# A change to a kernel

A Trainium2 kernel in raw Bass. Each change is traced through the code before it is run; then its result is given, and at the end why.

## The inputs

From the reference program:

~~~python
D_MODEL = 1024
BATCH = 1
SEQ = 256
DEPTH = 2
HEAD_DIM = 64
MOBA_HEADS = 8
MOBA_BLOCK = 256
MOBA_TOPK = 3
SB_HEADS = 8
MLA_HEADS = 8
MLA_Q_LORA = 256
MLA_KV_LORA = 128
MLA_NOPE = 64
MLA_ROPE = 32
MLA_V = 64
MLA_QK = MLA_NOPE + MLA_ROPE
ROPE_THETA = 500000.0
PARTIAL_ROT = HEAD_DIM // 4
Q_BLOCK = 128
D_FF = 2816
N_BRANCH = 3
BRANCH_W = 512
N_SUB = 3
EPS = 1e-6
MOBA_W = MOBA_HEADS * HEAD_DIM
SB_W = SB_HEADS * HEAD_DIM
SPLIT_1 = 3 * MOBA_W
SPLIT_2 = SPLIT_1 + 3 * SB_W
SPLIT_3 = SPLIT_2 + MLA_Q_LORA
SPLIT_4 = SPLIT_3 + MLA_KV_LORA
SPLIT_5 = SPLIT_4 + MLA_ROPE
N_IN = SPLIT_5 + N_BRANCH * D_MODEL
CHUNK = 64
N_MIXERS = 2
N_LAYERS_A = (DEPTH + 1) // 2
N_LAYERS_B = DEPTH // 2
A_HEADS = 8
A_HEAD_DIM = 64
A_V_DIM = 2 * A_HEAD_DIM
T5_BUCKETS = 32
T5_MAX_DIST = 1024
B_HEADS = 16
B_HEAD_DIM = D_MODEL // B_HEADS
LEFT_CHUNKS = 8
BAND = (LEFT_CHUNKS + 1) * CHUNK
MAX_REL = 256
N_EXPERTS = 16
N_GROUPS = 4
E_PER_GROUP = N_EXPERTS // N_GROUPS
TOPK_GROUPS = 1
def setup_inputs(seed=0):
    out = dict(first_inputs(seed))
    for name, value in second_inputs(seed + 1).items():
        if name != "x":
            out[name + "_2"] = value
    return out
def setup_inputs(seed=0):
    import zlib
    import numpy as np
    out = dict(_drawn_inputs(seed))
    spreads = {}
    factors = {'mla_q_norm': 3.23,
     'ada_b_2': 4.241,
     'norm_mix_g_2': 8.0,
     'norm_ffn_g_2': 3.979,
     't5_bias_2': 3.646,
     'a_q_gain_2': 8.0,
     'a_k_gain_2': 8.0,
     'a_lambda_2': 3.836,
     'a_subln_g_2': 8.0,
     'b_q_gain_2': 8.0,
     'b_k_gain_2': 8.0,
     'b_rel_bias_2': 8.0}
    for name, (base, spread) in spreads.items():
        noise = np.random.default_rng([zlib.crc32(name.encode()), seed]).standard_normal(out[name].shape)
        drawn = base * np.exp(spread * noise) if base else spread * noise
        out[name] = __import__('jax').numpy.asarray(drawn.astype(out[name].dtype))
    for name, factor in factors.items():
        out[name] = (out[name] * factor).astype(out[name].dtype)
    return out
~~~

## The kernel

This version passes the check below. Parts that the changes do not touch are left out, as marked.

~~~python
from contextlib import ExitStack
import math
import numpy as np
import concourse.bass as bass
from concourse import mybir
F32 = mybir.dt.float32
F32R = mybir.dt.float32r
ACT = mybir.ActivationFunctionType
ALU = mybir.AluOpType
AX = mybir.AxisListType.X
P = 128
S = 256
NT = S // P
D = 1024
KT = D // P
DEPTH = 2
FF = 2816
HD = 64
# ... lines 19 to 24 left out
EXP, EF = 16, 512
GROUPS = 4
# ... lines 27 to 29 left out
BLK = 256
CW = 2048
SLOTS = 64
# ... lines 33 to 43 stand in the diff
MOE_BLOCKS = EXP * EF // BLK
PROJ_W = 6 * 512 + QL + KVL + ROPE
MQ, MK = 1536, 2304
# ... lines 47 to 70 left out
    at = {}
    def use(*what):
        at[what] = len(at)
# ... lines 74 to 90 left out
        self.turns = {s: [] for s in range(slots)}
# ... lines 92 to 105 left out
        return dict(n=16, u=len(self.tr_at) + 2, th=4, tf=2 + (4 if y else 0), req=4 + y, src=4 + y, sq=4 + y, po=3, hu=9, fo=3,
                    sc=16, mx=16, pr=16, ov=self.slots)
# ... lines 108 to 117 left out
for _name, _w in (("ident", P), ("ones", P), ("tri", P), ("before", P), ("slots", P), ("twin", SLOTS), ("causal", 384), ("strict", 384),
                  ("cos_p", NT * 8), ("sin_p", NT * 8), ("cos_m", NT * 16), ("sin_m", NT * 16),
                  ("rank", NT * EXP), ("grank", NT * GROUPS)):
    CONST[_name] = (_at, _at + _w)
    _at += _w
# ... lines 123 to 129 stand in the diff
N_VEC = _at
def make_plan():
    steps = []
    for l in range(DEPTH):
        steps += [("norm", 3 * l), ("ffn", 3 * l, FFN_BLOCKS, None), ("resid", 3 * l)]
# ... lines 135 to 142 left out
    at = dict.fromkeys(kinds, 0)
    plan = []
    for step in steps:
        plan.append((step, dict(at)))
        kind = step[0]
        uses = {
            "norm": dict(u=4, th=4, tf=4, req=NT, src=1),
            "mixer": dict(n=MIX_CHUNKS, u=len(MIX_TR), th=8, tf=2, req=1, src=1, sc=24, mx=16, pr=24, ov=24, st=8, mg=4,
                          po=6, hu=MIX_HALVES, fo=len(MIX_BLOCKS)),
            "out": dict(n=4, u=2, tf=2),
            "route": dict(u=3, th=1), "heads": (DIFF if step[1] == "a" else BAND).counts() if kind == "heads" else {},
            "backT": dict(u=4, th=4),
# ... lines 155 to 161 stand in the diff
            used = dict(req=NT if step[1] < 6 else 0)
        else:
            used = uses[kind]
        for name, c in used.items():
# ... lines 166 to 193 left out
MOE_TR = moe_events()
MOE_TURNS = 2 + len(MOE_TR)
def moe_up_at(n0, e, j):
# ... lines 197 to 210 stand in the diff
    unit_base = {k: FIRST_UNITS + FFN_UNITS * i for i, (k, _) in enumerate(dense_steps)}
    assert FIRST_UNITS + FFN_UNITS * len(dense_steps) == UNITS and FFN_BLOCKS == FFN_UNITS + 2
    assert block_order(FFN_BLOCKS)[0] == 2
    with ExitStack() as ctx:
        def sb(name, shape, dt=F32):
            return ctx.enter_context(nc.sbuf_tensor(name, shape, dt))
        def sem(name):
            return ctx.enter_context(nc.semaphore(name))
# ... lines 219 to 230 left out
        proj = sb("proj", [P, NT, PROJ_W])
# ... lines 232 to 240 left out
        qk = sb("qk", [P, 16, S])
# ... lines 242 to 244 left out
        hid_hi = yT_hi[:, 0:2, :].rearrange("p a s -> p (a s)")
        hid_lo = yT_lo[:, 0:2, :].rearrange("p a s -> p (a s)")
        tf_at = nc.sbuf_base
        tf = sb("tf", [P, 2, 512])
        prob = sb("prob", [P, 2, 384])
        soft_p = sb("soft_p", [P, 2, 384])
        mv = sb("mv", [P, NT, 512])
        z_mix = sb("z_mix", [P, NT, D])
        probT = pair[:].rearrange("p a t c -> p a (t c)")[:, :, 0:384]
# ... lines 254 to 267 stand in the diff
        nmax = sb("nmax", [P, 2, 2])
        rsum = sb("rsum", [P, 2, 2])
        rinv = sb("rinv", [P, 2, 2])
        lam = sb("lam", [P, 4 * HD])
        lam_s = sb("lam_s", [P, 4])
        rw = sb("rw", [P, KT * EXP])
        rw_hi = sb("rw_hi", [P, KT * EXP], F32R)
# ... lines 275 to 282 left out
        acc = ctx.enter_context(nc.psum_tensor("acc", [P, 4, 512], F32))
        gu = ctx.enter_context(nc.psum_tensor("gu", [P, 2, 512], F32))
        tr = ctx.enter_context(nc.psum_tensor("tr", [P, 2, 512], F32))
        h_banks = [acc[:, j, :] for j in range(4)] + [gu[:, j, :] for j in range(2)]
        landed = [sem(f"landed{i}") for i in range(STAGES)]
# ... lines 288 to 290 left out
        tr_full = sem("tr_full")
        tr_free = sem("tr_free")
# ... lines 293 to 320 left out
        bias_ld = [sem("bias_ld0"), sem("bias_ld1")]
        vec_ld = sem("vec_ld")
        ld = sem("ld")
# ... lines 324 to 335 stand in the diff
        count_ready = sem("count_ready")
        pick_ready = sem("pick_ready")
        both_ready = sem("both_ready")
        rwhi_ready = sem("rwhi_ready")
        rw_ready = sem("rw_ready")
        lam_dot = sem("lam_dot")
        lam_exp = sem("lam_exp")
        mh_ready = sem("mh_ready")
        st_out = sem("st_out")
        N_LD = 5
# ... lines 346 to 349 left out
        ident, ones, tri = cst("ident"), cst("ones"), cst("tri")
        block = ctx.enter_context(nc.Block())
        @block.sync
        def _(sp):
            def chunk(n, i=0, rounds=1):
                if not isinstance(i, int) or n >= STAGES:
                    sp.wait_ge(chunk_ready, n + 1 - STAGES + STAGES * rounds * i)
                at = bass.ds(n + STAGES * rounds * i, 1)
                sp.dma_start(stage[:, n % STAGES, :], wstream[at].rearrange("a p c -> (a p) c")).then_inc(
                    landed[n % STAGES], 16)
            def ada_slice(unit, q, i=0):
                m = SLICES * unit + q
                if not isinstance(i, int) or m >= SLICES:
                    sp.wait_ge(slice_sum, m + 1 - SLICES + 2 * SLICES * i)
                at = bass.ds(m + 2 * SLICES * i, 1)
                sp.dma_start(ada_stage[:, q, :], ada_stream[at].rearrange("a p c -> (a p) c")).then_inc(
                    ada_landed[q], 16)
            def stream(n, end):
                turns = (end - n) // STAGES
                if turns > 1:
                    with sp.Fori(0, turns) as i:
                        for s in range(STAGES):
                            chunk(n + s, i)
# ... lines 373 to 384 stand in the diff
                    sp.wait_ge(x_ready, NT * k)
                    for q in range(SLICES):
                        ada_slice(unit_base[k], q)
                stream(n0 + 8, n0 + 12)
                with sp.Fori(0, (FFN_UNITS - 1) // 2) as i:
# ... lines 390 to 396 left out
            sp.wait_ge(x_ready, NT * NSUB)
# ... lines 398 to 400 left out
        def _(pool):
# ... lines 402 to 426 left out
        def _(act):
            ups = 0
            def hi(n, i=0, rounds=1):
                act.wait_ge(landed[n % STAGES], 16 * (n // STAGES + 1) + 16 * rounds * i)
                act.wait_ge(pe_used, n + 1 + STAGES * rounds * i)
                act.activation(w_hi[:, n % PARTS, :], stage[:, n % STAGES, :], ACT.Copy).then_inc(hi_ready, 1)
            def ahead(n):
                if n < n_chunks:
                    hi(n)
                    hi(n + 1)
            def own(ins):
                nonlocal ups
# ... lines 439 to 452 stand in the diff
            act.activation(lam_s[:, 2:4], lam_s[:, 0:2], ACT.Exp).then_inc(lam_exp, 1)
            def squares(b, srcs):
                for i, (src, width) in enumerate(srcs):
                    ins = act.activation(tok[:, i % 2, 0:width], src, ACT.Square, scale=width ** -0.5,
                                         accum_out=ss[:, i:i + 1])
                    if i < len(srcs) - 1:
                        own(ins)
                ins.then_inc(rs_req, 1)
            def mean_square(b, t, src, at):
                if b["req"] + t:
                    act.wait_ge(rs_req, b["req"] + t)
                act.activation(pair[:].rearrange("p a t c -> p (a t c)"), src, ACT.Square, scale=D ** -0.5,
                               accum_out=ss[:, at:at + 1]).then_inc(rs_req, 1)
            def take_hi(b, rounds, dst, plain, width=512):
                for r in range(rounds):
                    if plain:
                        act.wait_ge(tr_full, b["u"] + r + 1)
                        src = tr[:, (b["u"] + r) % 2, :]
                    else:
                        act.wait_ge(tf_ready, b["tf"] + r + 1)
                        src = tf[:, (b["tf"] + r) % 2, :]
# ... lines 474 to 483 stand in the diff
                        act.wait_ge(hid_ready, g0 + g + 2 * i)
                    act.activation(pair[:, 0], gu[:, :, 0:BLK], ACT.Silu).then_inc(sg_ready, 1)
# ... lines 486 to 492 stand in the diff
                def block_(g, i=0):
                    hi(n0 + 3 * g - 1, i)
# ... lines 495 to 501 stand in the diff
                    block_(1 + peeled, i)
# ... lines 503 to 509 stand in the diff
                def copy_both(e, j):
                    act.wait_ge(chunk_ready, moe_up_at(n0, e, j) + 2)
                    act.activation(both[:, j, :], gu[:, j, :], ACT.Copy).then_inc(both_ready, 1)
                def silu(e):
                    u = u0 + MOE_TR["turn", e]
                    act.wait_ge(tr_full, u + 1)
                    act.activation(sgT[:], tr[:, u % 2, 0:4 * SLOTS], ACT.Silu).then_inc(sg_ready, 2)
                def y_high(e, h):
# ... lines 518 to 520 left out
                    act.wait_ge(tr_full, u + 1)
                    act.activation(y_parts[h][0][:], tr[:, u % 2, :], ACT.Copy,
                                   scale=slot_w[:, q % 2, e % 4:e % 4 + 1]).then_inc(th_ready, 1)
# ... lines 524 to 532 left out
                act.nop().then_inc(hi_ready, 3 * MOE_BLOCKS)
                ahead(n0 + 3 * MOE_BLOCKS)
            def moe_dense(b):
                n0, g0, u0 = b["n"], b["hid"], b["u"] + 2
                def silu(g, i=0):
# ... lines 538 to 540 left out
                    act.activation(pair[:, 0], gu[:, :, 0:BLK], ACT.Silu).then_inc(sg_ready, 1)
                def turn_hi(g, i=0):
                    act.wait_ge(tr_full, u0 + g + 1 + 2 * i)
                    dst = yT_hi[:, 2 * (g % 2):2 * (g % 2) + 2, :].rearrange("p a s -> p (a s)")
                    act.activation(dst, tr[:, (u0 + g) % 2, :], ACT.Copy).then_inc(th_ready, 1)
# ... lines 546 to 567 left out
            def heads(b, hd):
# ... lines 569 to 572 left out
                def used(c):
# ... lines 574 to 578 left out
                def square(i):
                    if i >= 2:
                        act.wait_ge(rs_req, b["req"] + i - 1)
                    if i < 4:
                        at, scale = 1024 * (i % 2) + 512 * (i // 2), HD ** -0.5
                    else:
                        act.wait_ge(o_free, b["ov"] + 4 * (i - 3))
                        at, scale = 512 * (i - 4), 128 ** -0.5
                    act.activation(tok[:, :, 512 * (i % 2):512 * (i % 2) + 512], proj[:, :, at:at + 512], ACT.Square,
                                   scale=scale).then_inc(sq_ready, 1)
# ... lines 589 to 592 left out
                def weights(a):
                    act.wait_ge(m_ready, b["mx"] + a + 1)
                    for q, (lo, w) in enumerate(((0, 128), (128, 256))):
                        ins = act.activation(prob[:, a % 2, lo:lo + w], prob[:, a % 2, lo:lo + w], ACT.Exp,
                                             bias=nmax[:, a % 2, q:q + 1], accum_out=rsum[:, a % 2, q:q + 1])
# ... lines 598 to 659 left out
            def mixer(b, l):
# ... lines 661 to 708 left out
                def weights(s_):
                    act.wait_ge(m_ready, b["mx"] + s_ + 1)
                    for q, (lo, w) in enumerate(((0, 128), (128, 256))):
                        ins = act.activation(prob[:, s_ % 2, lo:lo + w], prob[:, s_ % 2, lo:lo + w], ACT.Exp,
                                             bias=nmax[:, s_ % 2, q:q + 1], accum_out=rsum[:, s_ % 2, q:q + 1])
# ... lines 714 to 767 left out
            for step, b in plan:
                kind = step[0]
                if kind == "norm":
                    k = step[1]
                    for t in range(NT):
                        act.wait_ge(x_ready, NT * (k - 1) + t + 1) if k else act.wait_ge(ld, 16 * N_LD)
# ... lines 774 to 780 stand in the diff
                    most = act.value_load(fullest_i[0:1, 0:1], min_val=0, max_val=S)
                    with act.If(most <= SLOTS):
                        moe(b, l)
                    with act.Else():
                        moe_dense(b)
                        act.nop().then_inc(both_ready, 2 * EXP)
# ... lines 787 to 800 left out
                elif kind == "route":
                    act.wait_ge(tr_full, b["u"] + 1)
                    act.activation(tf[0:EXP, 0, 0:S], tr[0:EXP, b["u"] % 2, 0:S], ACT.Exp, scale=-1.0).then_inc(th_ready, 1)
                    for j in range(8):
                        act.wait_ge(h_full, 8 * step[1] + j + 1)
                        part, t, half = j // 4, j // 2 % 2, j % 2
                        act.activation((h_hi, h_lo)[part][:, t, half * 512:(half + 1) * 512], h_banks[j % 6],
                                       ACT.Copy).then_inc(h_ready, 1)
        @block.vector
        def _(dve):
            ups = 0
            turn, per_turn = 0, 0
            def own(ins):
                nonlocal ups
                ups += 1
                ins.then_inc(dve_up, 1)
                dve.wait_ge(dve_up, ups + per_turn * turn)
            def lo(n, i=0, rounds=1):
                dve.wait_ge(hi_ready, n + 1 + STAGES * rounds * i)
                dve.tensor_tensor(w_lo[:, n % PARTS, :], stage[:, n % STAGES, :], w_hi[:, n % PARTS, :].bitcast(F32),
                                  ALU.subtract).then_inc(chunk_ready, 1)
            def ahead(n):
                if n < n_chunks:
                    lo(n)
                    lo(n + 1)
            def flat(ap):
                return ap.rearrange("p a b -> p (a b)")
            def take_lo(b, rounds, dst_hi, dst_lo, cols=None, width=(512, 512, 512, 512)):
                def rest(r):
                    dve.wait_ge(th_ready, b["th"] + r + 1)
# ... lines 831 to 835 left out
                for r in range(rounds):
                    if cols:
                        dve.wait_ge(tr_full, b["u"] + r + 1)
                        if r >= 2:
                            dve.wait_ge(tr_free, b["u"] + r + 1)
                        for a in range(width[r] // S):
                            c0, c1, op1 = cols(2 * r + a)
                            ins = dve.tensor_scalar(tf[:, (b["tf"] + r) % 2, a * S:(a + 1) * S],
                                                    tr[:, (b["u"] + r) % 2, a * S:(a + 1) * S], c0, c1, ALU.mult, op1)
                        ins.then_inc(tf_ready, 1)
                        if r:
                            rest(r - 1)
                    else:
# ... lines 849 to 897 stand in the diff
                dve.tensor_tensor(rw_lo[:], rw[:], rw_hi[:].bitcast(F32), ALU.subtract).then_inc(rw_ready, 1)
                lam4 = lam[:].rearrange("p (a b e) -> p a b e", a=2, b=2)
                dots = rope_t[:, 0, :].rearrange("p (a e) -> p a e", a=2)
                own(dve.tensor_tensor(dots, lam4[:, :, 0, :], lam4[:, :, 1, :], ALU.mult))
                dve.tensor_reduce(lam_s[:, 0:2], dots, AX, ALU.add).then_inc(lam_dot, 1)
# ... lines 903 to 925 stand in the diff
                else:
                    own(ins)
            def ffn(b, k, nb):
# ... lines 929 to 955 stand in the diff
                    silu(g - 1, i)
                    add(2)
                    lo(n0 + 3 * g, i)
                    add(3)
# ... lines 960 to 979 stand in the diff
                u0 = b["u"] + 2
                def select(q):
                    places = cst("slots")[:, 0:SLOTS].unsqueeze(1).to_broadcast([P, 2, SLOTS])
# ... lines 983 to 987 left out
                def take(what, dst):
                    u = u0 + MOE_TR[what]
                    dve.wait_ge(tr_full, u + 1)
                    dve.tensor_copy(dst, tr[:, u % 2, 0:dst.shape[-1]]).then_inc(tr_free, 1)
                def gathered(q, i):
                    take(("g", q, i), flat(got[q % 2][:, 2 * i:2 * i + 2, :]))
                def extra(e):
                    for what in moe_extra(e):
# ... lines 996 to 999 left out
                        elif what[0] == "pick":
                            _, q, x = what
# ... lines 1002 to 1004 left out
                def hidden(e):
                    u = u0 + MOE_TR["turn", e]
                    dve.wait_ge(sg_ready, b["hid"] + 2 * (e + 1))
                    dve.tensor_tensor(hidT[:], sgT[:], tr[:, u % 2, 4 * SLOTS:8 * SLOTS], ALU.mult).then_inc(tr_free, 1)
                def y_low(e, h):
                    u, q = u0 + MOE_TR["y", e, h], e // 4
                    dve.wait_ge(th_ready, th0 + 2 * e + h + 1)
                    dve.scalar_tensor_tensor(y_parts[h][1][:], tr[:, u % 2, :], slot_w[:, q % 2, e % 4:e % 4 + 1],
                                             y_parts[h][0][:].bitcast(F32), ALU.mult, ALU.subtract).then_inc(tr_free, 1)
# ... lines 1014 to 1126 left out
                    dve.tensor_copy(probT[:, s_ % 2, :], turned("turn", s_)[:, 0:384]).then_inc(tr_free, 1)
# ... lines 1128 to 1376 left out
            for step, b in plan:
# ... lines 1378 to 1434 left out
                elif kind == "route":
# ... lines 1436 to 1438 left out
                    pairs = rt[:, 7, :]
# ... lines 1440 to 1491 left out
        def _(pe):
# ... lines 1493 to 1500 left out
            def columns(n, dst, k0, kts, first, last, width=512, src=(hT_hi, hT_lo), i=0, pitch=512):
# ... lines 1502 to 1522 left out
            def turn(u, srcs, i=0, per=0, scaled=None):
                if scaled is None:
                    pe.wait_ge(tr_free, u + 1 + per * i)
                else:
                    pe.wait_ge(tf_ready, scaled)
                for j, src in enumerate(srcs):
                    rows_ = src.shape[-1]
                    ins = pe.transpose(tr[0:rows_, u % 2, j * P:(j + 1) * P], src, ident)
                ins.then_inc(tr_full, 1)
            def gate_row(b, u, tf0=None):
                tf0 = b["tf"] if tf0 is None else tf0
                for r in range(2):
                    pe.wait_ge(tf_ready, tf0 + r + 1)
                    pe.wait_ge(tr_free, u + r + 1)
                    pe.matmul(tr[:, (u + r) % 2, :], ones, tf[:, (tf0 + r) % 2, :], start=True,
                              stop=True).then_inc(tr_full, 1)
# ... lines 1539 to 1545 stand in the diff
                    columns(n, lambda t: gu[:, t, :], 4 * half, 4, half == 0, half == 1, i=i)
# ... lines 1547 to 1584 stand in the diff
                u0 = b["u"] + 2
                def bank(what):
                    u = u0 + MOE_TR[what]
                    pe.wait_ge(tr_free, u + 1)
                    return tr[:, u % 2, :]
                def taken(what):
                    pe.wait_ge(tr_free, u0 + MOE_TR[what] + 1 + 2)
                def gather(q, i):
# ... lines 1593 to 1599 left out
                    ins.then_inc(tr_full, 1)
                def extra(e):
                    for what in moe_extra(e):
                        if what[0] == "g":
                            gather(*what[1:])
                        elif what[0] == "pick":
# ... lines 1606 to 1609 left out
                            ins.then_inc(tr_full, 1)
                        else:
# ... lines 1612 to 1617 left out
                            ins.then_inc(tr_full, 1)
# ... lines 1619 to 1738 left out
                def u_of(*what):
                    return b["u"] + hd.tr_at[what]
# ... lines 1741 to 1852 left out
            def mixer(b, l):
                n0, f0, o0 = b["n"], b["fo"], b["ov"]
                c0 = 6 * 512
                def u_of(*what):
                    return b["u"] + MIX_TR[what]
# ... lines 1858 to 2014 left out
                copied("yT", 1, 1)
                for s_ in range(SLOT_HEADS, len(MIX_FILL)):
# ... lines 2017 to 2031 stand in the diff
                    pe.wait_ge(src_ready, b["src"] + 1)
                    for r in range(4):
                        u = b["u"] + r
                        pe.wait_ge(tf_ready, b["tf"] + r - 1) if r >= 2 else pe.wait_ge(tr_free, u + 1)
# ... lines 2036 to 2038 left out
                        ins.then_inc(tr_full, 1)
                elif kind == "ffn" and not step[3]:
                    ffn(b, step[2], step[1])
                elif kind == "ffn":
# ... lines 2043 to 2047 left out
                    with pe.Else():
                        moe_dense(b)
                        pe.wait_ge(tr_full, b["u"] + 2 + MOE_BLOCKS)
                        pe.nop().then_inc(tr_full, MOE_TURNS - MOE_BLOCKS - 2)
# ... lines 2052 to 2098 left out
def constants():
    c = np.zeros((P, N_CONST), np.float32)
    def put(name, v):
        c[:, CONST[name][0]:CONST[name][1]] = np.asarray(v, np.float32).reshape(P, -1)
    r = np.arange(P)
    put("ident", np.eye(P))
    put("ones", np.ones((P, P)))
    put("tri", (r[:, None] >= r[None, :]))
    put("before", (r[:, None] < r[None, :]))
    put("slots", np.tile(r, (P, 1)))
    put("twin", np.concatenate([np.eye(SLOTS), np.eye(SLOTS)], 0))
    keep = r[None, :] <= r[:, None]
    put("causal", np.where(np.concatenate([keep, np.ones((P, P), bool), keep], 1), 0.0, -BIG))
    keep = r[:, None] < r[None, :]
    put("strict", np.where(np.concatenate([keep, np.ones((P, P), bool), keep], 1), 0.0, -BIG))
    for name, rot in (("p", ROT), ("m", ROPE)):
        inv = np.power(np.float32(THETA), -np.arange(0, rot, 2, dtype=np.float32) / np.float32(rot)).astype(np.float32)
        ang = np.arange(S, dtype=np.float32)[:, None] * inv[None, :]
        for f, fn in (("cos", np.cos), ("sin", np.sin)):
            put(f"{f}_{name}", fn(ang).astype(np.float32).reshape(NT, P, rot // 2).transpose(1, 0, 2))
    put("rank", np.tile(np.arange(EXP, 0, -1), (P, NT)))
    put("grank", np.tile(np.arange(GROUPS, 0, -1), (P, NT)))
    return c
# ... lines 2122 to 2131 left out
def weight_stream(a):
    n_chunks = make_plan()[-1][1]["n"]
    w = np.zeros((n_chunks, P, CW), np.float32)
    at = 0
    def tiles(m, kt, width):
        return m.reshape(kt, P, width).transpose(1, 0, 2)
    def add(block, pitch=None):
        nonlocal at
        kt, width = block.shape[1], block.shape[2]
        pitch = pitch or width
        w[at].reshape(P, CW)[:, :kt * pitch].reshape(P, kt, pitch)[:, :, :width] = block
        at += 1
    def ffn(blocks):
        held = None
        for g, u, d in blocks:
            for half in range(2):
                r = slice(512 * half, 512 * half + 512)
                add(np.concatenate([tiles(g[r], 4, BLK), tiles(u[r], 4, BLK)], 2))
            if held is not None:
                add(held)
            held = tiles(d, 2, D)
        add(held)
# ... lines 2154 to 2156 left out
    def col_blocks(m, width=512):
        for half in range(2):
            add(tiles(m[512 * half:512 * half + 512], 4, width), 512)
    for l in range(DEPTH):
        dense_ffn(l, 0)
        w_in = a["mix_w_in"][l]
        def columns(c, part, width=512):
# ... lines 2164 to 2172 left out
        for what in MIX_FILL:
            if what[0] == "J":
                columns(512 * what[1], what[2])
            elif what[0] == "G":
                _, n, half, part = what
                columns(PROJ_W + n * D + half * 512, part)
            else:
                _, n, half = what
# ... lines 2181 to 2184 left out
    for l, which in enumerate("ab"):
# ... lines 2186 to 2189 left out
        for e in range(EXP + 1):
            for j in range(2):
                if e < EXP:
                    for half in range(2):
                        r, c = slice(512 * half, 512 * half + 512), slice(BLK * j, BLK * j + BLK)
                        add(np.concatenate([tiles(a["moe_w_gate_2"][l, e][r, c], 4, BLK),
                                            tiles(a["moe_w_up_2"][l, e][r, c], 4, BLK)], 2))
                if e and j == 0:
                    for half in range(2):
                        add(tiles(a["moe_w_down_2"][l, e - 1][:, 512 * half:512 * half + 512], 4, 512))
    assert at == n_chunks, (at, n_chunks)
# ... lines 2201 to 2215 stand in the diff
    put("post", a["norm_post"])
    put("q_norm", a["mla_q_norm"])
    put("kv_norm", a["mla_kv_norm"])
    for name, src in (("a_q", "a_q_gain_2"), ("a_k", "a_k_gain_2"), ("b_q", "b_q_gain_2"), ("b_k", "b_k_gain_2")):
        put(name, np.tile(a[src][0], 2))
    put("subln", a["a_subln_g_2"])
    return v
def kernel(**inputs):
    import concourse.bacc as _bacc
    from concourse.bass_utils import run_bass_kernel_spmd as _run
    a = {k: np.asarray(v) for k, v in inputs.items()}
# ... lines 2227 to 2233 stand in the diff
    }
    arrays = {k: np.ascontiguousarray(v) for k, v in arrays.items()}
    nc = _bacc.Bacc("TRN2", target_bir_lowering=False, num_devices=1, dynamic_dma_scratch_size=1024)
# ... lines 2237 to 2241 left out
~~~

## The check

Each version is built for the chip and then run in the instruction-level simulator with its race detector on. The run must end, and the outputs must be finite and agree with the reference within bounds. A version can fail by a data race, a semaphore race, a deadlock, NaN or inf, wrong values, a read of memory that it has not written, or a refusal by the build. The simulator fills memory that was never written with NaN and refuses most reads of bytes that still belong to an earlier tile.

## Change 1, to the kernel above

~~~diff
--- before.py
+++ after.py
@@ -33,11 +33,11 @@
 STAGES = 6
 PARTS = 3
 NVEC = DEPTH * 9 + DEPTH * 6
-UW = 768
-UC = UW // P
-UNITS = NVEC * D // UW
-FIRST_UNITS = 3 * D // UW
-SLICES = 4
+SLICES = 3
+UC = 2 * SLICES
+UNITS = NVEC * KT // UC
+FIRST_UNITS = 3 * KT // UC
+NORM_SLICES = KT
 FFN_UNITS = 9
 NSUB = DEPTH * 3 + DEPTH * 2
 FFN_BLOCKS = FF // BLK
@@ -123,7 +123,7 @@
 N_CONST = _at
 VEC = {}
 _at = 0
-for _name, _w in (("c", KT), ("c_2", KT), ("ada_b", NVEC * KT), ("pre", NSUB * KT), ("post", DEPTH * 3 * KT),
+for _name, _w in (("ada_b", NVEC * KT), ("pre", NSUB * KT), ("post", DEPTH * 3 * KT),
                   ("q_norm", DEPTH * 2), ("kv_norm", DEPTH), ("a_q", 1), ("a_k", 1), ("subln", 1), ("b_q", 1), ("b_k", 1)):
     VEC[_name] = (_at, _at + _w)
     _at += _w
@@ -155,7 +155,7 @@
         }
         if kind == "ffn":
             nb = step[2]
-            used = dict(n=3 * nb, u=nb + 2 + (0 if step[3] else FFN_UNITS), th=nb, tf=2, hid=nb)
+            used = dict(n=3 * nb, u=nb + 2, th=nb, tf=2, hid=nb)
             if step[3]:
                 used.update(u=MOE_TURNS)
         elif kind == "resid":
@@ -197,14 +197,12 @@
     return n0 + 2 * j if e == 0 else n0 + 6 * e - 2 + 4 * j
 def moe_down_at(n0, e, h):
     return n0 + 6 * e + (6 if e < EXP - 1 else 4) + h
-def ffn_order(start, units):
-    if not units:
-        return (lambda g: start + 2 + g), None, 2
-    return (lambda g: start + 2 + (g if g < 2 else 2 * g - 2)), (lambda g: start + 2 + 2 * g - 1), 4
+def hidden_turn(start, g):
+    return start + (g if g < 2 else g + 2)
 def block_order(nb):
     peeled = 1 if nb % 2 == 0 else 2
     return peeled, (nb - 1 - peeled) // 2
-def build(nc, wstream, ada_stream, xin, const_in, vec_in, bgate_in, lam_in, rbias_in, t5_in, rel_in, rw_in, out):
+def build(nc, wstream, ada_stream, c_in, xin, const_in, vec_in, bgate_in, lam_in, rbias_in, t5_in, rel_in, rw_in, out):
     plan = make_plan()
     n_chunks = plan[-1][1]["n"]
     dense_steps = [(step[1], b["n"]) for step, b in plan if step[0] == "ffn" and not step[3]]
@@ -254,14 +252,11 @@
         bias_in = proj[:, :, 3072:3456]
         rope_t = soft_p[:].rearrange("p a c -> p (a c)")[:, 0:512].rearrange("p (i w) -> p i w", i=4)
         both = pair[:].rearrange("p a t c -> p a (t c)")
-        ada_stage = proj[:].rearrange("p t c -> p (t c)")[:, 0:SLICES * 2 * UW].rearrange("p (q c) -> p q c", q=SLICES)
-        ada_acc = qk[:, 0:6, :].rearrange("p a s -> p (a s)").rearrange("p (b c) -> p b c", b=2)
+        ada_stage = proj[:].rearrange("p t c -> p (t c)")[:, 0:SLICES * 2 * D].rearrange("p (q c) -> p q c", q=SLICES)
         const = sb("const", [P, N_CONST])
         vec = sb("vec", [P, N_VEC])
         mod = sb("mod", [P, NVEC, KT])
-        c_act = sb("c_act", [P, 2 * KT])
-        c_unit = sb("c_unit", [P, UNITS, KT])
-        c_tmp = sb("c_tmp", [P, 2 * KT])
+        c_row = sb("c_row", [P, D])
         ss = sb("ss", [P, 64])
         rs = sb("rs", [P, 64])
         mhalf = sb("mhalf", [P, 64])
@@ -324,12 +319,12 @@
         act_up = sem("act_up")
         dve_up = sem("dve_up")
         pool_up = sem("pool_up")
-        c_exp = sem("c_exp")
+        c_ld = sem("c_ld")
+        c_ready = sem("c_ready")
         ada_landed = [sem(f"ada_landed{q}") for q in range(SLICES)]
-        half_sum = sem("half_sum")
         slice_sum = sem("slice_sum")
         sq_ready = sem("sq_ready")
-        ada_sum = sem("ada_sum")
+        ada_done = sem("ada_done")
         h_full = sem("h_full")
         h_ready = sem("h_ready")
         sent_ready = sem("sent_ready")
@@ -373,12 +368,12 @@
                     n += turns * STAGES
                 for m in range(n, end):
                     chunk(m)
-            for unit in range(FIRST_UNITS + 1):
-                for q in range(SLICES):
-                    ada_slice(unit, q)
-                    if unit >= FIRST_UNITS - 1 and q % 4 < 3:
-                        chunk(3 * (unit - FIRST_UNITS + 1) + q)
-            n = STAGES
+            n = 0
+            for m in range((FIRST_UNITS + 1) * SLICES):
+                ada_slice(m // SLICES, m % SLICES)
+                if m >= NORM_SLICES - 3 and n < 8:
+                    chunk(n)
+                    n += 1
             for k, n0 in dense_steps:
                 stream(n, n0 + 8)
                 if k:
@@ -439,14 +434,15 @@
                 ups += 1
                 ins.then_inc(act_up, 1)
                 act.wait_ge(act_up, ups)
+            act.dma_start(z_mix[:, 0, :], c_in[0].partition_broadcast(P)).then_inc(c_ld, 16)
             act.dma_start(vec[:], vec_in).then_inc(vec_ld, 16)
             act.dma_start(const[:], const_in).then_inc(ld, 16)
             act.dma_start(x[:], xin.rearrange("(t p) d -> p t d", p=P)).then_inc(ld, 16)
             act.dma_start(rw[:], rw_in).then_inc(ld, 16)
             act.dma_start(rbias[:], rbias_in.partition_broadcast(P)).then_inc(ld, 16)
             act.dma_start(lam[:], lam_in.partition_broadcast(P)).then_inc(ld, 16)
-            act.wait_ge(vec_ld, 16)
-            act.activation(c_tmp[:], vec[:, 0:2 * KT], ACT.Exp, scale=-1.0).then_inc(c_exp, 1)
+            act.wait_ge(c_ld, 16)
+            act.activation(c_row[:], z_mix[:, 0, :], ACT.Silu).then_inc(c_ready, 1)
             act.wait_ge(ld, 16 * N_LD)
             act.activation(rw_hi[:], rw[:], ACT.Copy).then_inc(rwhi_ready, 1)
             act.wait_ge(lam_dot, 1)
@@ -474,10 +470,14 @@
                     w = width[r] if isinstance(width, tuple) else width
                     d = dst[:, 2 * r:2 * r + w // S, :].rearrange("p a s -> p (a s)")
                     act.activation(d, src[:, 0:w], ACT.Copy).then_inc(th_ready, 1)
-            def ffn(b, nb, units):
+            def ffn(b, nb, k):
                 peeled, turns = block_order(nb)
                 n0, g0 = b["n"], b["hid"]
-                u_of, _, per_turn = ffn_order(b["u"], units)
+                if k == 2:
+                    act.dma_start(z_mix[:, 0, :], c_in[1].partition_broadcast(P)).then_inc(c_ld, 16)
+                if k == 3:
+                    act.wait_ge(c_ld, 32)
+                    act.activation(z_mix[:, 1, :], z_mix[:, 0, :], ACT.Silu).then_inc(c_ready, 1)
                 def silu(g, i=0):
                     act.wait_ge(pe_used, n_b(g) + 1 + PARTS + STAGES * i)
                     if not isinstance(i, int) or g >= 1:
@@ -486,7 +486,7 @@
                 def n_b(g):
                     return n0 + 1 if g == 0 else n0 + 3 * g
                 def turn_hi(g, u, i=0):
-                    act.wait_ge(tr_full, u + 1 + per_turn * i)
+                    act.wait_ge(tr_full, u + 1 + 2 * i)
                     if not isinstance(i, int) or g >= 1:
                         act.wait_ge(pe_used, n0 + 3 * g + 1 + 1 + PARTS + STAGES * i)
                     act.activation(hid_hi, tr[:, u % 2, :], ACT.Copy).then_inc(th_ready, 1)
@@ -495,7 +495,7 @@
                     silu(g - 1, i)
                     hi(n0 + 3 * g, i)
                     hi(n0 + 3 * g + 1, i)
-                    turn_hi(g - 1, u_of(g - 1), i)
+                    turn_hi(g - 1, hidden_turn(b["u"], g - 1), i)
                 for g in range(1, 1 + peeled):
                     block_(g)
                 with act.Fori(0, turns) as i:
@@ -503,7 +503,7 @@
                     block_(2 + peeled, i)
                 silu(nb - 1)
                 hi(n0 + 3 * nb - 1)
-                turn_hi(nb - 1, u_of(nb - 1))
+                turn_hi(nb - 1, hidden_turn(b["u"], nb - 1))
                 ahead(n0 + 3 * nb)
             def moe(b, l):
                 n0, u0 = b["n"], b["u"] + 2
@@ -774,7 +774,7 @@
                         mean_square(b, t, x[:, t, :], t)
                     take_hi(b, 4, hT_hi, False)
                 elif kind == "ffn" and not step[3]:
-                    ffn(b, step[2], True)
+                    ffn(b, step[2], step[1])
                 elif kind == "ffn":
                     l = (step[1] - 3 * DEPTH) // 2
                     act.wait_ge(count_ready, l + 1)
@@ -849,49 +849,42 @@
                         rest(r)
                 if cols:
                     rest(rounds - 1)
-            def gate_row(b, k, u, between=None, tf0=None):
-                dve.wait_ge(tr_free, u + 2)
-                tf0 = b["tf"] if tf0 is None else tf0
+            def gate_factors(k, tf0):
                 for r in range(2):
                     for j in range(4):
                         ins = dve.tensor_scalar(tf[:, (tf0 + r) % 2, j * P:(j + 1) * P], ident,
                                                 mod[:, 3 * k + 2, 4 * r + j:4 * r + j + 1], None, ALU.mult)
                     ins.then_inc(tf_ready, 1)
-                if between:
-                    between()
+            def gate_copies(u):
                 for r in range(2):
                     dve.wait_ge(tr_full, u + r + 1)
                     dve.tensor_copy(tok[:, 0, r * 512:(r + 1) * 512], tr[:, (u + r) % 2, :]).then_inc(tr_free, 1)
+            def gate_row(b, k, u, between=None, tf0=None):
+                dve.wait_ge(tr_free, u + 2)
+                gate_factors(k, b["tf"] if tf0 is None else tf0)
+                if between:
+                    between()
+                gate_copies(u)
             dve.nop().then_inc(tr_free, 2)
-            dve.wait_ge(vec_ld, 16)
-            dve.wait_ge(c_exp, 1)
-            own(dve.tensor_scalar(c_tmp[:], c_tmp[:], 1.0, None, ALU.add))
-            own(dve.reciprocal(c_tmp[:], c_tmp[:]))
-            own(dve.tensor_tensor(c_act[:], c_tmp[:], vec[:, 0:2 * KT], ALU.mult))
-            split_at = DEPTH * 9 * D // UW
-            for u_from, u_to, c0 in ((0, split_at, 0), (split_at, UNITS, KT)):
-                ins = dve.tensor_copy(c_unit[:, u_from:u_to, :],
-                                      c_act[:, c0:c0 + KT].unsqueeze(1).to_broadcast([P, u_to - u_from, KT]))
-            own(ins)
-            mod_flat, c_flat = flat(mod[:]), flat(c_unit[:])
+            mod_flat = flat(mod[:])
             mods = mod[:].rearrange("p (k v) c -> p k v c", v=3)
-            def ada_add(unit, k, i=0):
+            def ada_column(unit, k, i=0):
                 q, j = k // 2, k % 2
-                m, total = SLICES * unit + q, ada_acc[:, unit % 2, :]
                 if j == 0:
                     dve.wait_ge(ada_landed[q], 16 * (unit + 1) + 32 * i)
-                w = ada_stage[:, q, j * UW:(j + 1) * UW]
-                at = KT * unit + k
-                c = c_flat[:, at:at + 1] if isinstance(i, int) else c_flat[:, bass.ds(at + 2 * KT * i, 1)]
+                w, at = ada_stage[:, q, j * D:(j + 1) * D], UC * unit + k
+                dst = mod_flat[:, at:at + 1] if isinstance(i, int) else mod_flat[:, bass.ds(at + 2 * UC * i, 1)]
+                ins = dve.scalar_tensor_tensor(w, w, 1.0, c_row[:], ALU.mult, ALU.mult, accum_out=dst)
                 if j:
-                    dve.wait_ge(half_sum, m + 1 + 2 * SLICES * i)
-                elif not isinstance(i, int) or m:
-                    dve.wait_ge(slice_sum, m + 2 * SLICES * i)
-                if k == 0:
-                    ins = dve.tensor_scalar(total, w, c, None, ALU.mult)
+                    ins.then_inc(slice_sum, 1)
+            def ada_bias(at, width, i=0):
+                dve.wait_ge(slice_sum, (at + width) // 2 + 2 * SLICES * i)
+                base = VEC["ada_b"][0] + at
+                if isinstance(i, int):
+                    dst, bias = mod_flat[:, at:at + width], vec[:, base:base + width]
                 else:
-                    ins = dve.scalar_tensor_tensor(total, w, c, total, ALU.mult, ALU.add)
-                ins.then_inc(slice_sum if j else half_sum, 1)
+                    dst, bias = mod_flat[:, bass.ds(at + 2 * UC * i, width)], vec[:, bass.ds(base + 2 * UC * i, width)]
+                dve.tensor_tensor(dst, dst, bias, ALU.add).then_inc(ada_done, 1)
             def side_constants():
                 dve.wait_ge(ld, 16 * N_LD)
                 dve.wait_ge(rwhi_ready, 1)
@@ -903,23 +896,28 @@
                 dve.wait_ge(lam_exp, 1)
                 own(dve.tensor_tensor(lam_s[:, 0:1], lam_s[:, 3:4], lam_s[:, 2:3], ALU.subtract))
                 own(dve.tensor_scalar(lam_s[:, 0:1], lam_s[:, 0:1], -0.2, None, ALU.add))
-            for unit in range(FIRST_UNITS):
-                dve.wait_ge(ada_sum, unit + 1)
-                for k in range(KT):
-                    ada_add(unit, k)
-                if unit == 0:
-                    side_constants()
-            dve.wait_ge(ada_sum, FIRST_UNITS + 2)
-            n_first = FIRST_UNITS * UC
-            own(dve.tensor_tensor(mod_flat[:, 0:n_first], acc[:, 0, 0:n_first],
-                                  vec[:, VEC["ada_b"][0]:VEC["ada_b"][0] + n_first], ALU.add))
-            ahead(0)
+            dve.wait_ge(c_ready, 1)
+            for m in range(NORM_SLICES):
+                if m == NORM_SLICES - 1:
+                    lo(0)
+                for j in range(2):
+                    ada_column(m // SLICES, 2 * (m % SLICES) + j)
+            dve.wait_ge(vec_ld, 16)
+            ada_bias(0, 2 * NORM_SLICES)
+            dve.wait_ge(ld, 16 * N_LD)
+            def late_gate():
+                ada_bias(2 * NORM_SLICES, KT)
+                dve.wait_ge(ada_done, 2)
+                gate = mods[:, 0, 2, :]
+                own(dve.scalar_tensor_tensor(gate, gate, 1.0, vec[:, VEC["post"][0]:VEC["post"][0] + KT], ALU.add, ALU.mult))
+                own(dve.tensor_scalar(gate, gate, 0.5, None, ALU.mult))
             def factors(k):
                 scale, gate = mods[:, k, 1, :], mods[:, k, 2, :]
                 def gain(name):
                     return vec[:, VEC[name][0] + k * KT:VEC[name][0] + (k + 1) * KT]
+                dve.wait_ge(ada_done, 2 + 4 * k if k else 1)
                 ins = dve.scalar_tensor_tensor(scale, scale, 1.0, gain("pre"), ALU.add, ALU.mult)
-                if k < 6:
+                if 0 < k < 6:
                     own(dve.scalar_tensor_tensor(gate, gate, 1.0, gain("post"), ALU.add, ALU.mult))
                     if k % 3 != 1:
                         own(dve.tensor_scalar(gate, gate, 0.5, None, ALU.mult))
@@ -929,27 +927,24 @@
                 peeled, turns = block_order(nb)
                 n0, g0, th0 = b["n"], b["hid"], b["th"]
                 sg, hid = pair[:, 0], pair[:, 1]
-                u_of, u_unit, per_turn_u = ffn_order(b["u"], True)
                 def silu(g, i=0):
                     dve.wait_ge(sg_ready, g0 + g + 1 + 2 * i)
                     dve.tensor_tensor(hid, sg, gu[:, :, BLK:2 * BLK], ALU.mult).then_inc(hid_ready, 1)
                 def turn_lo(g, i=0):
                     dve.wait_ge(th_ready, th0 + g + 1 + 2 * i)
-                    dve.tensor_tensor(hid_lo, tr[:, u_of(g) % 2, :], hid_hi.bitcast(F32),
+                    dve.tensor_tensor(hid_lo, tr[:, hidden_turn(b["u"], g) % 2, :], hid_hi.bitcast(F32),
                                       ALU.subtract).then_inc(tr_free, 1)
-                def take_unit(g, i=0):
-                    at = UC * (unit_base[k] + g - 2)
-                    dve.wait_ge(tr_full, u_unit(g) + 1 + per_turn_u * i)
-                    if isinstance(i, int):
-                        dst, bias = mod_flat[:, at:at + UC], vec[:, VEC["ada_b"][0] + at:VEC["ada_b"][0] + at + UC]
-                    else:
-                        dst = mod_flat[:, bass.ds(at + 2 * UC * i, UC)]
-                        bias = vec[:, bass.ds(VEC["ada_b"][0] + at + 2 * UC * i, UC)]
-                    dve.tensor_tensor(dst, tr[:, u_unit(g) % 2, 0:UC], bias, ALU.add).then_inc(tr_free, 1)
                 def block_(g, i=0):
-                    def add(*tiles):
-                        for c in tiles if g >= 2 else ():
-                            ada_add(unit_base[k] + g - 2, c, i)
+                    def add(*columns):
+                        for c in columns:
+                            if g >= 2:
+                                ada_column(unit_base[k] + g - 2, c, i)
+                            elif k == 0:
+                                at = 2 * NORM_SLICES + c
+                                ada_column(at // UC, at % UC)
+                    if g == 2:
+                        dve.wait_ge(tr_free, b["u"] + 2)
+                        gate_factors(k, b["tf"])
                     add(0)
                     lo(n0 + 3 * g - 1, i)
                     add(1)
@@ -960,20 +955,33 @@
                     lo(n0 + 3 * g + 1, i)
                     add(4)
                     turn_lo(g - 1, i)
+                    if g == 2:
+                        gate_copies(b["u"] + 2)
                     add(5)
-                    if g >= 3:
-                        take_unit(g - 1, i)
-                    add(6, 7)
-                gate_row(b, k, b["u"])
-                for g in range(1, 1 + peeled):
+                    if g >= 2:
+                        ada_bias(UC * (unit_base[k] + g - 2), UC, i)
+                    elif k == 0:
+                        add(6, 7)
+                        late_gate()
+                if k == 0:
+                    lo(1)
+                    side_constants()
+                first, pairs = 1 + peeled, turns
+                for g in range(1, first):
                     block_(g)
-                with dve.Fori(0, turns) as i:
-                    block_(1 + peeled, i)
-                    block_(2 + peeled, i)
+                if k == 3:
+                    block_(first)
+                    dve.wait_ge(c_ready, 2)
+                    own(dve.tensor_copy(c_row[:], z_mix[:, 1, :]))
+                    first, pairs = first + 1, turns - 1
+                with dve.Fori(0, pairs) as i:
+                    block_(first, i)
+                    block_(first + 1, i)
+                if k == 3:
+                    block_(nb - 1)
                 silu(nb - 1)
                 lo(n0 + 3 * nb - 1)
                 turn_lo(nb - 1)
-                take_unit(nb - 1)
                 ahead(n0 + 3 * nb)
             def moe(b, k, l):
                 n0, th0 = b["n"], b["th"]
@@ -1539,7 +1547,6 @@
             def ffn(b, nb, k=None):
                 peeled, turns = block_order(nb)
                 n0, g0 = b["n"], b["hid"]
-                u_of, u_unit, per_turn = ffn_order(b["u"], k is not None)
                 def up(n, half, g, i=0):
                     if half == 0:
                         pe.wait_ge(hid_ready, g0 + g + 2 * i)
@@ -1547,38 +1554,27 @@
                 def turn_hidden(g, i=0):
                     hid = pair[:, 1]
                     pe.wait_ge(hid_ready, g0 + g + 1 + 2 * i)
-                    turn(u_of(g), [hid[:, t, c * P:(c + 1) * P] for c in range(2) for t in range(NT)], i, per_turn)
+                    turn(hidden_turn(b["u"], g), [hid[:, t, c * P:(c + 1) * P] for c in range(2) for t in range(NT)], i, 2)
                 def down(n, g, first=False, last=False, i=0):
-                    pe.wait_ge(tr_free, u_of(g) + 1 + 2 + per_turn * i)
+                    pe.wait_ge(tr_free, hidden_turn(b["u"], g) + 1 + 2 + 2 * i)
                     rows(n, lambda k, t: tuple(v[:, (2 * k + t) * P:(2 * k + t + 1) * P] for v in (hid_hi, hid_lo)),
                          first, last, i)
-                def sum_unit(g, i=0):
-                    unit, u = unit_base[k] + g - 2, u_unit(g)
-                    pe.wait_ge(slice_sum, SLICES * (unit + 1) + 2 * SLICES * i)
-                    pe.wait_ge(tr_free, u + 1 + per_turn * i)
-                    for j in range(UC):
-                        ins = pe.matmul(tr[:, u % 2, j:j + 1], ada_acc[:, unit % 2, j * P:(j + 1) * P], ones[:, 0:1],
-                                        start=True, stop=True)
-                    ins.then_inc(tr_full, 1)
                 def block_(g, i=0):
                     up(n0 + 3 * g - 1, 0, g, i)
                     turn_hidden(g - 1, i)
-                    if k is not None and g >= 3:
-                        sum_unit(g - 1, i)
                     up(n0 + 3 * g, 1, g, i)
+                    if g == 2:
+                        gate_row(b, b["u"] + 2)
                     down(n0 + 3 * g + 1, g - 1, isinstance(i, int) and g == 1, False, i)
                 for half in range(2):
                     pe.wait_ge(tr_free, b["u"] + 2 * half)
                     up(n0 + half, half, 0)
-                gate_row(b, b["u"])
                 for g in range(1, 1 + peeled):
                     block_(g)
                 with pe.Fori(0, turns) as i:
                     block_(1 + peeled, i)
                     block_(2 + peeled, i)
                 turn_hidden(nb - 1)
-                if k is not None:
-                    sum_unit(nb - 1)
                 down(n0 + 3 * nb - 1, nb - 1, False, True)
             def moe(b, l):
                 n0 = b["n"]
@@ -2017,15 +2013,7 @@
                     for t in range(NT):
                         fill(s_, t)
             pe.nop().then_inc(pe_used, PARTS)
-            pe.nop().then_inc(ada_sum, 2)
             pe.wait_ge(ld, 16 * N_LD)
-            for unit in range(FIRST_UNITS):
-                pe.wait_ge(slice_sum, SLICES * (unit + 1))
-                for j in range(UC):
-                    at = unit * UC + j
-                    ins = pe.matmul(acc[:, 0, at:at + 1], ada_acc[:, unit % 2, j * P:(j + 1) * P], ones[:, 0:1],
-                                    start=True, stop=True)
-                ins.then_inc(ada_sum, 1)
             for step, b in plan:
                 kind = step[0]
                 if kind == "norm":
@@ -2201,15 +2189,13 @@
     return w
 def modulation_stream(a):
     w = np.concatenate([a[name][l] for name in ("ada_w", "ada_w_2") for l in range(DEPTH)], 1)
-    w = w.reshape(SLICES, 2, P, UNITS, UW).transpose(3, 0, 2, 1, 4)
-    return w.reshape(UNITS * SLICES, P, 2 * UW)
+    w = w.T.reshape(UNITS * SLICES, 2, P, D).transpose(0, 2, 1, 3)
+    return w.reshape(UNITS * SLICES, P, 2 * D)
 def column_vectors(a):
     v = np.zeros((P, N_VEC), np.float32)
     def put(name, *parts):
         cols = np.concatenate([np.asarray(p).reshape(-1, P).T for p in parts], 1)
         v[:, VEC[name][0]:VEC[name][1]] = cols
-    put("c", a["c"])
-    put("c_2", a["c_2"])
     put("ada_b", a["ada_b"], a["ada_b_2"])
     second = [p for l in range(DEPTH) for p in (a["norm_mix_g_2"][l], a["norm_ffn_g_2"][l])]
     put("pre", a["norm_pre"], *second)
@@ -2227,7 +2213,8 @@
     t5_win, rel_win = bias_windows(a)
     rw = a["router_w_2"].reshape(KT, P, EXP).transpose(1, 0, 2).reshape(P, KT * EXP)
     arrays = {
-        "wstream": weight_stream(a), "ada_stream": modulation_stream(a), "x_in": a["x"][0], "const_in": constants(), "vec_in": column_vectors(a),
+        "wstream": weight_stream(a), "ada_stream": modulation_stream(a),
+        "c_in": np.stack([np.asarray(a["c"]).reshape(D), np.asarray(a["c_2"]).reshape(D)]), "x_in": a["x"][0], "const_in": constants(), "vec_in": column_vectors(a),
         "bgate_in": a["mix_b_gate"].reshape(DEPTH, 3 * D), "lam_in": a["a_lambda_2"].reshape(4 * HD),
         "rbias_in": a["router_bias_2"], "t5_in": t5_win, "rel_in": rel_win,
         "rw_in": rw,
~~~

### Trace

1. Hunks in order.
- Constants: `SLICES = 3`, `UC = 6`, `UNITS`, `FIRST_UNITS`, `NORM_SLICES = 8`.
- `VEC`: `c` and `c_2` leave `vec`.
- Plan: a dense ffn takes `nb + 2` turns of `tr`.
- `hidden_turn` replaces `ffn_order`; `build` takes `c_in`.
- SBUF: `ada_stage` is reshaped inside `proj`; `ada_acc`, `c_act`, `c_unit`, `c_tmp` go; `c_row` [P, 1024] comes.
- Semaphores: `c_ld`, `c_ready`, `ada_done` in; `c_exp`, `half_sum`, `ada_sum` out.
- SP: start-up order of slices and chunks.
- ACT: loads c, writes `c_row` by Silu; `ffn` loads the second c at k = 2 and applies Silu at k = 3.
- DVE: gate row split in two; `ada_column`, `ada_bias`; `side_constants` moves from after unit 0 to `ffn` at k = 0; `lo(0)` moves into the slice loop; block order at k = 3.
- PE: `sum_unit` and the start-up sums go; the gate row moves to block 2.
- Host: `modulation_stream` is transposed, `c_in` is added.

2. Counts. NVEC = 18 + 12 = 30, so UNITS = 30·8/6 = 40 and FIRST_UNITS = 24/6 = 4. The plan's dense steps are k = 0, 2, 3, 5 with bases 4, 13, 22, 31, and 4 + 4·9 = 40, so the assert holds. `ada_stage` needs 3·2·1024 = 6144 columns of the 2·3488 = 6976 in `proj`, as many as before (4·2·768). These close.

3. Is there room? `c_row` adds 1024 words. `c_act`, `c_unit` and `c_tmp` remove 16 + 320 + 16, and `vec` loses 16, so growth is 656 words, 2624 bytes per partition. The full total cannot be formed from the printed lines.

4. Host layout. `w.T` rows are modulation outputs. Slice m holds rows 256m..256m+255 as two halves of 128 rows by 1024. Half j of slice m is therefore column 2m + j of `mod_flat`, and `at = UC * unit + k` with k = 2q + j and m = 3·unit + q gives the same number. The dot with `c_row` over 1024 columns is the wanted sum. The names in `arrays` follow the order of `build`'s parameters; the call itself is left out.

5. Second c. Columns from 18·8 = 144, unit 24, need c_2. At k = 3 blocks 2 and 3 handle units 22 and 23; `dve.wait_ge(c_ready, 2)` and the copy come after `block_(first)` with first = 3. Then 3 pairs cover blocks 4 to 9, and `block_(nb - 1)` covers block 10. The switch falls at unit 24, so this closes.

6. SP start-up. Fifteen slices are issued. Slice m ≥ 3 waits `slice_sum >= m - 2`. Chunks 0 to 7 follow slices m = 5 to 12. Chunk 0 is issued after slice 5, which needs `slice_sum` 3. DVE reaches 3 once slices 0 to 2 are multiplied, so chunk 0 lands. Slice 7 needs `slice_sum` 5, also reachable. Each stage slot is overwritten only after its previous slice has been counted, so the in-place product is ordered against the next DMA.

7. ACT start-up, all lines printed from `def _(act)` to `def squares`. After the definitions of `hi`, `ahead` and `own`, the stream is: the DMAs, `act.wait_ge(c_ld, 16)`, Silu to `c_row` with `c_ready` + 1, `act.wait_ge(ld, 16 * N_LD)` (five loads, 80), the copy to `rw_hi` with `rwhi_ready` + 1, then `act.wait_ge(lam_dot, 1)`. Next comes the Exp on `lam_s`. No call of `hi` stands before that wait. Who raises `lam_dot`, and when?

8. `lam_dot` is raised by `dve.tensor_reduce(lam_s[:, 0:2], dots, AX, ALU.add).then_inc(lam_dot, 1)` inside `side_constants`. The old program called it when `unit == 0` had been handled, before any `lo`. That call is removed; the new one is under `if k == 0:` in DVE's `ffn`, after `lo(1)`, hence after the norm step of the plan.

9. DVE start-up by hand.
- `dve.nop()` gives `tr_free` = 2; `dve.wait_ge(c_ready, 1)` is met by ACT.
- m = 0: columns 0 and 1, `slice_sum` = 1.
- m = 3: unit 1, q = 0, waits `ada_landed[0] >= 32`; `slice_sum` = 4.
- m = 6: `ada_landed[0] >= 48`; `slice_sum` = 7.
- m = 7: `if m == NORM_SLICES - 1: lo(0)` comes first.

`lo(0)` runs `dve.wait_ge(hi_ready, 1)`.

10. Can `hi_ready` reach 1? `hi(0)` is `act.activation(w_hi[...]...).then_inc(hi_ready, 1)` on ACT. Every place where it could be called comes later in ACT's stream than `act.wait_ge(lam_dot, 1)`. The other printed increment, `act.nop().then_inc(hi_ready, 3 * MOE_BLOCKS)`, is also on ACT and belongs to a moe step. ACT stands at `lam_dot >= 1`; DVE stands at `hi_ready >= 1` and cannot reach `side_constants`. The cycle is closed.

11. Might the other engines break it? PE's `pe.nop().then_inc(pe_used, PARTS)` satisfies only the second wait of `hi(0)`, `hi(1)` and `hi(2)`, and ACT is not there yet. SP moves bytes and raises `landed` and `ada_landed`, neither of which is waited for here. SP itself soon stops: `slice_sum` remains 7, so slice 10, needing 8, is not issued. Some of the pool's lines are left out, but they are unchanged. In the old program `lam_dot` came from `side_constants` and the high halves of chunks came from ACT's `hi`.

12. Does the cycle depend only on `lo(0)`? Were `lo(0)` passed, DVE would still have to execute norm k = 0 before `ffn`. That norm takes squares from ACT's `mean_square`, and `lo(1)` before `side_constants` needs `hi_ready` 2. ACT supplies both only after the `lam_dot` wait. The ordering fault stands twice.

13. Does anything fail earlier? `c_row` is written before `c_ready` is raised. `z_mix[:, 0, :]` is filled before the Silu reads it, by `act.wait_ge(c_ld, 16)`. Each `ada_stage` half is read after its `ada_landed` count, which has one DMA outstanding per q. `accum_out` writes distinct columns of `mod_flat`. For the output of `scalar_tensor_tensor` with an accumulator, the Trainium skill describes an accumulator read that goes to its own destination; it gives no refusal for this form. Nothing in the printed start-up lines fails first.

14. PE in block 2: the up-projection of block 0 uses `tr_free` b["u"] and b["u"] + 2, and the gate row takes turns u + 2 and u + 3, between hidden turns u + 1 and u + 4. `hidden_turn(2)` = 4 agrees, and the total is nb + 2 = 13. This closes, but is never reached.

15. Forecast: the first thing met on every schedule is the mutual wait between ACT at `lam_dot` and DVE at `hi_ready` inside `lo(0)`. No possible race ranks above it. The run should stop in start-up, with `slice_sum` at 7 and no output written.

Verdict before the run: it deadlocks (chance of passing: 3 in 100).

### Result

The version deadlocked.

~~~text
DeadlockException: Deadlock detected!
simulate(): machine quiescent with 21 timeline(s) still parked — deadlock:
  core 0 I-1030: parked on SemWait { wait: SyncWait { sync_type: semaphore, id: 164, ant_name: Some("lam_dot"), wait_mode: sem_ge_imm, wait_value: Some(1), wait_reg: None }, receive_overhead_ns: 8 }
  core 0 I-3205: parked on SemWait { wait: SyncWait { sync_type: semaphore, id: 107, ant_name: Some("hi_ready"), wait_mode: sem_ge_imm, wait_value: Some(1), wait_reg: None }, receive_overhead_ns: 7 }
  core 0 I-7160: parked on SemWait { wait: SyncWait { sync_type: semaphore, id: 117, ant_name: Some("src_ready"), wait_mode: sem_ge_imm, wait_value: Some(1), wait_reg: None }, receive_overhead_ns: 12 }
  core 0 I-841: parked on SemWait { wait: SyncWait { sync_type: semaphore, id: 115, ant_name: Some("rs_req"), wait_mode: sem_ge_imm, wait_value: Some(1), wait_reg: None }, receive_overhead_ns: 35 }
[cut]
~~~

## Trying a fix

Steps 7 to 10 found it: I-1030 is ACT at `lam_dot` 1, I-3205 is DVE at `hi_ready` 1 in `lo(0)`. The moved `side_constants` set it off. ACT's wait and Exp must follow the norm, as step 12 requires. The message is cut after I-841.

~~~diff
--- before.py
+++ after.py
@@ -446,6 +446,4 @@
             act.wait_ge(ld, 16 * N_LD)
             act.activation(rw_hi[:], rw[:], ACT.Copy).then_inc(rwhi_ready, 1)
-            act.wait_ge(lam_dot, 1)
-            act.activation(lam_s[:, 2:4], lam_s[:, 0:2], ACT.Exp).then_inc(lam_exp, 1)
             def squares(b, srcs):
                 for i, (src, width) in enumerate(srcs):
@@ -474,4 +472,7 @@
                 peeled, turns = block_order(nb)
                 n0, g0 = b["n"], b["hid"]
+                if k == 0:
+                    act.wait_ge(lam_dot, 1)
+                    act.activation(lam_s[:, 2:4], lam_s[:, 0:2], ACT.Exp).then_inc(lam_exp, 1)
                 if k == 2:
                     act.dma_start(z_mix[:, 0, :], c_in[1].partition_broadcast(P)).then_inc(c_ld, 16)
~~~

ACT now likely reaches `hi(0)` and `hi(1)` in a left-out call before the plan, then the squares of norm 0, and meets `lam_dot` at the start of `ffn`, where DVE raises it after `lo(1)`. Counts of `lam_dot` and `lam_exp` stay one each and no space is added. The remaining risk is what the deadlock hid: the accumulated columns, the gate turns in block 2, or the reuse of `z_mix`. The printed counts of these close. Chance of passing: 80 in 100.

The patched version passed the check.

The pass confirms that the start-up cycle is gone and that no second fault lay behind it in the simulator; the patched version was not run on a chip. The patch cures the fault and gives up only the early Exp on `lam_s`. "must follow the norm" holds only while `side_constants` stays after norm 0 in DVE's stream; calling it before `lo(0)` was another place to mend. The `hi(0)` and `hi(1)` calls before the plan were a guess at left-out lines.

## Why change 1 failed

The deciding rule comes from the code: each engine meets its waits in program order, so a wait also holds back every increment that stands behind it. Before the change `side_constants()` ran at `if unit == 0:`, ahead of `ahead(0)`, so ACT was released before DVE needed a high half. A chip should hang as well, though this was not run on one; the Trainium skill's page "Debugging Trainium Hangs" names unsatisfiable semaphore waits as a cause of hangs.

The trace in hindsight. The forecast was right, and steps 7 to 10 decided it. Step 12's second wait, by `lo(1)` before `side_constants`, is the same fault; the patched version keeps DVE's order but lets ACT reach its chunk and norm work first, so it no longer blocks. The pass also settles in the simulator what the accumulator form in step 13 left open: the in-place product with `accum_out` is accepted. Step 11 leaned on unseen pool lines, called unchanged.

To carry over. When a change moves a block that raises a semaphore later on one engine, find the engine that waits for it and check that nothing the first engine now needs before that block sits behind the wait.
